# A change to a kernel

A Trainium2 kernel in raw Bass. Each change is traced through the code before it is run; then its result is given, and at the end why.

## The inputs

From the reference program:

~~~python
D_MODEL = 1024
BATCH = 1
SEQ = 256
DEPTH = 2
DEC_BATCH = 8
DEC_SEQ = 1
PAST_LEN = 2048
PAGE_SIZE = 128
MIX_WIDTH = D_MODEL
HG_WIDTH = MIX_WIDTH // 2
HG_HEADS = 4
HG_DK = HG_WIDTH // HG_HEADS
HG_DV = HG_DK
POOL_WIDTH = MIX_WIDTH - HG_WIDTH
POOL_WINDOWS = (2, 4, 8, 16)
POOL_GROUPS = len(POOL_WINDOWS)
POOL_GROUP_W = POOL_WIDTH // POOL_GROUPS
POOL_BUF = max(POOL_WINDOWS) - 1
IN_WIDTH = 4 * HG_WIDTH + POOL_WIDTH
CHUNK = 64
D_FF = 2816
N_EXPERTS = 8
TOP_K = 2
D_FF_E = 1408
N_DENSE = (DEPTH + 1) // 2
N_MOE = DEPTH // 2
EPS = 1e-6
kernel_name = "hgrn2_pool_hybrid_decoder_step"
_drawn_inputs = setup_inputs
def setup_inputs(seed: int = 0) -> dict:
    key = jax.random.key(seed)
    ks = jax.random.split(key, 24)
    f32 = jnp.float32
    def nrm(k, shape, scale):
        return jax.random.normal(k, shape, f32) * scale
    return {
        "x_prompt": nrm(ks[0], (BATCH, SEQ, D_MODEL), 1.0),
        "x_sample": nrm(ks[1], (DEC_BATCH, DEC_SEQ, D_MODEL), 1.0),
        "state_hgrn": nrm(ks[2], (DEPTH, DEC_BATCH, HG_HEADS, HG_DK, HG_DV), 0.5),
        "state_pool": nrm(ks[3], (DEPTH, DEC_BATCH, POOL_BUF, POOL_WIDTH), 1.0),
        "lb_logits": nrm(ks[4], (DEPTH, HG_WIDTH), 0.5),
        "norm_mix": 1.0 + nrm(ks[5], (DEPTH, D_MODEL), 0.02),
        "w_in": nrm(ks[6], (DEPTH, D_MODEL, IN_WIDTH), D_MODEL ** -0.5),
        "w_o": nrm(ks[7], (DEPTH, MIX_WIDTH, D_MODEL), MIX_WIDTH ** -0.5),
        "hg_norm": 1.0 + nrm(ks[8], (DEPTH, HG_WIDTH), 0.02),
        "pool_w": nrm(ks[9], (DEPTH, POOL_GROUPS, POOL_GROUP_W, POOL_GROUP_W), POOL_GROUP_W ** -0.5),
        "pool_scale": 1.0 + nrm(ks[10], (DEPTH, POOL_WIDTH), 0.1),
        "norm_ffn": 1.0 + nrm(ks[11], (DEPTH, D_MODEL), 0.02),
        "ffn_w_gate": nrm(ks[12], (N_DENSE, D_MODEL, D_FF), D_MODEL ** -0.5),
        "ffn_w_up": nrm(ks[13], (N_DENSE, D_MODEL, D_FF), D_MODEL ** -0.5),
        "ffn_w_down": nrm(ks[14], (N_DENSE, D_FF, D_MODEL), D_FF ** -0.5),
        "router": nrm(ks[15], (N_MOE, D_MODEL, N_EXPERTS), D_MODEL ** -0.5),
        "moe_w_gate": nrm(ks[16], (N_MOE, N_EXPERTS, D_MODEL, D_FF_E), D_MODEL ** -0.5),
        "moe_w_up": nrm(ks[17], (N_MOE, N_EXPERTS, D_MODEL, D_FF_E), D_MODEL ** -0.5),
        "moe_w_down": nrm(ks[18], (N_MOE, N_EXPERTS, D_FF_E, D_MODEL), D_FF_E ** -0.5),
        "norm_final": 1.0 + nrm(ks[19], (D_MODEL,), 0.02),
    }
def setup_inputs(seed=0):
    import zlib
    import numpy as np
    out = dict(_drawn_inputs(seed))
    spreads = {}
    factors = {'hg_norm': 4.005, 'norm_final': 8.009, 'norm_ffn': 3.549}
    for name, (base, spread) in spreads.items():
        noise = np.random.default_rng([zlib.crc32(name.encode()), seed]).standard_normal(out[name].shape)
        drawn = base * np.exp(spread * noise) if base else spread * noise
        out[name] = __import__('jax').numpy.asarray(drawn.astype(out[name].dtype))
    for name, factor in factors.items():
        out[name] = (out[name] * factor).astype(out[name].dtype)
    return out
~~~

## The kernel

This version passes the check below. Parts that the changes do not touch are left out, as marked.

~~~python
import concourse.bass as bass
from concourse import mybir
from contextlib import ExitStack
D_MODEL = 1024
SEQ = 256
DEC = 8
DEPTH = 2
T = SEQ + DEC
KT = D_MODEL // 128
HEADS = 4
HG_WIDTH = HEADS * 128
IN_WIDTH = 5 * HG_WIDTH
POOL_BUF = 15
WINDOWS = (2, 4, 8, 16)
D_FF = 2816
FT = D_FF // 128
N_EXPERTS = 8
D_FF_E = 1408
FE = D_FF_E // 128
EPS = 1e-6
CAP = 128
SEG = 128
ROWS = T // 3
TOKEN_TILES = ((0, ROWS), (ROWS, ROWS), (2 * ROWS, ROWS))
LAST_PROMPT = SEQ - 2 * ROWS
LEVELS = (1, 2, 4, 8, 16, 32, 64)
PAD = 16
C_IDENT, C_ONES, C_BEFORE, C_IOTA = 0, 128, 256, 384
C_MASK = 512
C_CORR = C_MASK + 128 * (1 + len(LEVELS))
C_PICK = C_CORR + 4 * PAD
C_LOWER = C_PICK + 4 * DEC
C_COLS = C_LOWER + N_EXPERTS * N_EXPERTS
V_MIX, V_FFN, V_FINAL, V_LB, V_HG, V_POOL = 0, 16, 32, 40, 48, 56
V_COLS = 64
RING = 4
PASSES = []
# ... lines 38 to 42 left out
PASS = {p[0]: p for p in PASSES}
GROUPS = (0, 1, 3, 2, 4)
# ... lines 45 to 48 left out
LAST_UNIT = _n
RAW_RING = 9
SPLIT_RING = 4
HEAD_UNITS = 2 * KT
TURN_UNITS = 2 * KT + FE
LOAD_AHEAD = 3
def build_program(nc, a, o):
# ... lines 56 to 58 left out
    ALU = mybir.AluOpType
    ACT = mybir.ActivationFunctionType
    AX = mybir.AxisListType
    ds = bass.ds
    ctx = ExitStack()
    with ctx:
        def sb(name, shape, dt=f32):
            return ctx.enter_context(nc.sbuf_tensor("sb_" + name, shape, dt))
        def sem(name):
            return ctx.enter_context(nc.semaphore(name))
# ... lines 69 to 71 left out
        before = consts[:, C_BEFORE:C_BEFORE + 128]
# ... lines 73 to 109 left out
        def at(name, shape, offset, dt=f32):
            size = 4
            for n in shape[1:]:
                size *= n
            assert arena_base + offset + size <= arena_end, (name, arena_base + offset + size - arena_end)
            return nc.alloc_sbuf_tensor_at("at_" + name, shape, dt, offset=arena_base + offset)
# ... lines 116 to 151 left out
        slot_hot = at("slot_hot", [128, N_EXPERTS, T], 65536, f32r)
# ... lines 153 to 173 left out
        h_saved = nc.dram_tensor("h_saved", (128, KT * T), f32).ap()
        bank = [ctx.enter_context(nc.psum_tensor(f"bank{i}", [128, 512], f32)) for i in range(8)]
# ... lines 176 to 203 left out
        router_in = sem("router_in"); logits_zeroed = sem("logits_zeroed"); routed = sem("routed"); route = sem("route"); route_exp = sem("route_exp")
        placed = sem("placed"); hot = sem("hot"); hot_turned = sem("hot_turned"); hot_copied = sem("hot_copied")
        logits_scaled = sem("logits_scaled"); tokens_turned = sem("tokens_turned"); rstd_turned = sem("rstd_turned")
        head_full = [sem(f"head_full{i}") for i in range(RING)]
        h_turned = sem("h_turned"); h_hi_done = sem("h_hi_done"); h_lo_done = sem("h_lo_done"); h_out = sem("h_out")
        gathered = sem("gathered"); packed_hi = sem("packed_hi"); packed_lo = sem("packed_lo"); gate_slots = sem("gate_slots")
        moe_full = [sem(f"moe_full{i}") for i in range(RAW_RING)]
        moe_hi = sem("moe_hi"); moe_lo = sem("moe_lo"); moe_used = sem("moe_used")
# ... lines 212 to 216 left out
        def unit_source(name, it, s):
            layer = int(name[-1])
            units = {"in": a["in_units"], "out": a["out_units"], "ffn_up": a["up_units"], "ffn_down": a["down_units"]}[name[:-1]][layer]
            return units[ds(RING * it + s, 1)].rearrange("a p k n -> p (a k) n")
        def wait_x(eng, version, kt):
            if version == 0:
                eng.wait_ge(x_in[kt // 2], 16)
            elif version in (1, 3):
                eng.wait_ge(bank_read, WO0[(version - 1) // 2] + kt + 1)
            else:
                eng.wait_ge(bank_read, DN0 + 2 * kt + 2)
        TURN = [("gate", 1, k) for k in range(KT)] + [("down", 0, k) for k in range(FE)] + [("up", 1, k) for k in range(KT)]
        SIDE = slice(288, 288 + HEADS * DEC)
        HG_SUMS = ((5, slice(0, HEADS * SEG), slice(0, SEG)), (6, slice(0, HEADS * DEC), slice(SEQ, T)), (4, slice(0, HEADS * SEG), slice(SEG, SEQ)))
        PIECES = ((0, 512), (512, 512), (1024, 384))
        CHOSEN, GAP, HALVED, ROUTED = 8, 16, 24, 27
        SQUARED = [0] + [4 + n * (2 * KT - 1) for n in range(4)]
        NORM_SUMS = ((3, 0), (4, 0), (4, 1))
        def in_bank(layer, it, s):
            return s + RING if layer == 0 and it == 1 else s
        def gather_bank(n):
            return n if n < 4 else 6 + n % 2
        def raw_slot(j, turn):
            return j % RING if turn is None else (j + RING) % RAW_RING
        def wait_raw(eng, j, turn):
            if turn is None:
                eng.wait_ge(head_full[j % RING], 16 * (j // RING + 1))
            else:
                eng.wait_ge(moe_full[raw_slot(j, turn)], 16 * (TURN_UNITS // RAW_RING * turn + j // RAW_RING + 1))
        block = ctx.enter_context(nc.Block())
        @block.sync
        def _(sp):
            for i in range(KT // 2):
                sp.dma_start(xT[:, 2 * i:2 * i + 2, :], a["x_cols"][:, 2 * i:2 * i + 2, :]).then_inc(x_in[i], 16)
            def load_state(layer):
                for i in range(4):
                    sp.dma_start(state[:, 2 * i:2 * i + 2, :, :], a["state_cols"][layer, :, 2 * i:2 * i + 2, :, :]).then_inc(state_in, 16)
            for name, n0, units, kts in PASSES:
                def load(it, s, check=True):
                    if check:
                        sp.wait_ge(lo_done, n0 + 4 * it + s - 3)
                    sp.dma_start(raw[s][:, 0:kts, :], unit_source(name, it, s)).then_inc(raw_full[s], 16)
# ... lines 259 to 287 left out
            def load_e(j, e, kind, k, turn=None):
                u = j if turn is None else HEAD_UNITS + TURN_UNITS * turn + j
                slot_n = raw_slot(j, turn)
                if turn is None and j < RING:
# ... lines 292 to 294 left out
                elif turn == 0 and j < RAW_RING - RING:
                    sp.wait_ge(packed_lo, 16)
                    sp.wait_ge(tail_out, 64)
                    sp.wait_ge(final_out, 32)
# ... lines 299 to 303 left out
                sp.dma_start(dst, src).then_inc((head_full if turn is None else moe_full)[slot_n], 16)
            for j in range(HEAD_UNITS):
                load_e(j, 0, ("gate", "up")[j // KT], j % KT)
            for e in range(N_EXPERTS - 1):
# ... lines 308 to 333 left out
        def _(gp):
# ... lines 335 to 342 left out
            def square_tile(version, out, kt):
                if kt == 0:
                    gp.wait_ge(summed, version)
                wait_x(gp, version, kt)
                n = SQUARED[version] + 2 * kt
                dst = out[:, kt, :] if kt == 0 else out[:, 1 + kt % 2, :]
                gp.tensor_tensor(dst, xT[:, kt, :], xT[:, kt, :], ALU.mult).then_inc(squared, 1)
                if kt:
                    gp.wait_ge(squared, n)
                    gp.tensor_tensor(out[:, 0, :], out[:, 0, :], dst, ALU.add).then_inc(squared, 1)
            def square_x(version, out):
                for kt in range(KT):
                    square_tile(version, out, kt)
            for layer in range(DEPTH):
                L = layer
# ... lines 358 to 368 left out
                def decay_state(h):
                    gp.wait_ge(state_in, 64 * (L + 1))
                    fs = proj[:, 1, h, SEQ:T].unsqueeze(2).broadcast_to([128, DEC, 128])
                    gp.tensor_tensor(state[:, :, h, :], state[:, :, h, :], fs, ALU.mult).then_inc(state_decayed, 1)
# ... lines 373 to 419 left out
        def _(act):
            act.dma_start(vecs[:, :], a["vecs"]).then_inc(vecs_in, 16)
            act.dma_start(raw[0][:, 0:KT, :], unit_source("in0", 0, 0)).then_inc(raw_full[0], 16)
            def split(s, k, n, kts, guard=True):
                act.wait_ge(raw_full[s], 16 * (k + 1))
                if guard:
                    act.wait_ge(unit_used, n - 3)
                act.activation(w_hi[s][:, 0:kts, :], raw[s][:, 0:kts, :], ACT.Copy).then_inc(hi_done, 1)
            def weight_pass(name, body, unroll=False, peel=False):
                i = [p[0] for p in PASSES].index(name)
# ... lines 430 to 466 left out
            def scale_x(version, kt):
                col = (V_MIX, V_FFN, V_MIX + KT)[version]
                wait_x(act, version, kt)
                tile = lambda t: t[:, kt, :] if isinstance(kt, int) else t[:, ds(kt, 1), :].rearrange("p a t -> p (a t)")
                gain = vecs[:, col + kt:col + kt + 1] if isinstance(kt, int) else vecs[:, ds(col + kt, 1)]
                act.activation(tile(act_hi), tile(xT), ACT.Copy, scale=gain).then_inc(norm_hi, 1)
            def inverse_root(nth, b=4):
                act.wait_ge(summed, nth + 1)
                act.activation(root[:, :], bank[b][:, 0:T], ACT.Ln, scale=1.0 / D_MODEL, bias=eps[:, :]).then_inc(rooted, 1)
                act.wait_ge(rooted, nth + 1)
                act.activation(rstd[:, :], root[:, :], ACT.Exp, scale=-0.5).then_inc(rstd_done, 1)
            act.wait_ge(eps_set, 1)
            for layer in range(DEPTH):
                L = layer
# ... lines 481 to 502 left out
                def exp_level(j):
                    half = (LEVELS + (SEG,))[j]
                    act.wait_ge(diff_done, 8 * L + j + 1)
                    d = diff[j % 2][:, :, :].rearrange("p h (n t) -> p (h n) t", t=2 * half)
                    right = d if half < SEG else decay[:, :, :].rearrange("p h (n t) -> p (h n) t", t=2 * half)
                    act.activation(d[:, :, 0:half], d[:, :, 0:half], ACT.Exp, scale=-1.0).then_inc(diff_exp, 1)
                    act.activation(d[:, :, half:], right[:, :, half:], ACT.Exp).then_inc(diff_exp, 1)
                ACT_LEVELS = {(3, 1): 0, (3, 2): 1, (3, 3): 2, (4, 0): 3, (4, 1): 4, (4, 2): 5, (4, 3): 6}
                weight_pass(f"in{L}", mixer_step, unroll=True)
                split(3, WO0[L] // 4, WO0[L] + 3, KT)
                def put(i):
                    act.wait_ge(scored, 17 * L + i + 1)
                    src = bank[4 + i % 4][:, :].rearrange("p (h t) -> p h t", h=HEADS)
                    if i == 16:
                        act.activation(scores_x[:, :, :], src, ACT.Copy).then_inc(scores_put, 1)
                        return
                    act.wait_ge(scores_taken, 12 * (L + 1))
                    half = LEVELS[i // 2 - 1]
                    for s0 in range(0, SEG, 2 * half):
                        t = slice(s0 + half, s0 + 2 * half)
                        done = act.activation(scores[s0:s0 + half, i % 2, :, t], src[s0:s0 + half, :, t], ACT.Copy)
                    done.then_inc(scores_put, 1)
                def square_heads(k, src):
                    act.activation(hgo_sq[:, :, HG_SUMS[k][2]], src, ACT.Square).then_inc(hgo_squared, 1)
                for i in range(2):
                    act.wait_ge(v_turned, 2 * L + i + 1)
                    act.activation(values[:, i, :], bank[i][:, :], ACT.Copy).then_inc(v_copied, 1)
                put(12)
                put(13)
# ... lines 532 to 556 left out
                for h in range(HEADS):
                    act.wait_ge(hgo_scaled, 16 * L + 12 + h + 1)
                    act.activation(mix_hi[:, h, :], hg_tmp[:, h, :], ACT.Copy).then_inc(mix_hi_done, 1)
                for i in range(2):
                    act.wait_ge(kdec_turned, 2 * L + i + 1)
                    act.activation(kdecT[:, i, :], bank[6 + i][:, :], ACT.Copy).then_inc(kdec_copied, 1)
                def copy_final():
                    act.wait_ge(final_state, L + 1)
                    act.activation(new_state[:, :, :], bank[6][:, :].rearrange("p (h v) -> p h v", h=HEADS), ACT.Copy).then_inc(final_copied, 1)
                def copy_tail():
                    act.wait_ge(tail_turned, L + 1)
                    act.activation(pool_tail[:, :], bank[7][0:POOL_BUF + DEC, :], ACT.Copy).then_inc(tail_copied, 1)
                def multiply_kv(b):
                    act.wait_ge(v_spread, 8 * L + b + 1)
                    if b >= 2:
                        act.wait_ge(state_done, 8 * L + b - 1)
                    for h in range(HEADS):
                        done = act.activation(outer[:, b % 2, h, :], bank[4 + b % 2][:, 128 * h:128 * (h + 1)], ACT.Copy,
                                              scale=keys[:, h, SEQ + b:SEQ + b + 1])
                    done.then_inc(outer_done, 1)
                def out_step(it, s):
                    if (it, s) == (0, 1):
                        copy_final()
                    if 4 * it + s and L == 0:
                        scale_x(1, 4 * it + s - 1)
                    if (it, s) == (0, 2):
                        copy_tail()
                    if 4 * it + s:
                        multiply_kv(4 * it + s - 1)
# ... lines 586 to 589 left out
                if layer == 0:
                    inverse_root(1, 7)
                    def ffn_step(it, s):
                        if s == 0 and isinstance(it, int) and it == 0:
                            return
                        it, s = (it, s - 1) if s else (it - 1, RING - 1)
                        i = s // 2
# ... lines 597 to 601 left out
                        else:
                            act.wait_ge(ffn_mult, 2 * it + i + 1)
                            act.activation(ffn_hi[:, ds(2 * it + i, 1), :].rearrange("p a t -> p (a t)"), gate_act[i][:, :], ACT.Copy).then_inc(ffn_hi_done, 1)
                    weight_pass("ffn_up0", ffn_step, peel=True)
                    ffn_step(FT // 2, 0)
                    def down_step(it, s):
                        if s >= 2:
                            scale_x(2, 2 * it + s - 2)
                    weight_pass("ffn_down0", down_step)
            def split_e(j, kts_cols, turn=None):
                u = j if turn is None else HEAD_UNITS + TURN_UNITS * turn + j
                wait_raw(act, j, turn)
                if turn is None and j < SPLIT_RING:
                    act.wait_ge(unit_used, LAST_UNIT)
                else:
                    act.wait_ge(moe_used, u - SPLIT_RING + 1)
                act.activation(w_hi[u % SPLIT_RING][:, 0:kts_cols, :], raw_e[raw_slot(j, turn)][:, 0:kts_cols, :], ACT.Copy).then_inc(moe_hi, 1)
            def round_packed(n):
                q, d = n // 4, n % 4
                act.wait_ge(gathered, n + 1)
                act.activation(packed[:, 2 * q:2 * q + 2, 0, 256 * d:256 * (d + 1)].rearrange("p e (d s) -> p e d s", d=2),
                               bank[gather_bank(n)][:, :].rearrange("p (d e s) -> p e d s", d=2, e=2), ACT.Copy).then_inc(packed_hi, 1)
            split_e(0, FE)
            inverse_root(3, 7)
            act.wait_ge(scaled_done, KT)
            act.dma_start(h_saved, scaled_m[:, :, :].rearrange("p k t -> p (k t)")).then_inc(h_out, 16)
            split_e(1, FE)
            act.wait_ge(rstd_turned, 1)
            for i, (_, rows) in enumerate(TOKEN_TILES):
                for c in range(2):
                    act.wait_ge(h_turned, 2 * i + c + 1)
                    act.activation(h_hi[0:rows, i, 512 * c:512 * (c + 1)], bank[(0, 1, 2, 3, 4, 6)[2 * i + c]][0:rows, :], ACT.Copy, scale=rstd_tok[0:rows, i:i + 1]).then_inc(h_hi_done, 1)
            act.wait_ge(route, GAP)
            act.activation(tops[:, 1, :], tops[:, 1, :], ACT.Exp).then_inc(route_exp, 1)
            act.wait_ge(state_out, 32)
            def silu_gate(e, u):
                act.wait_ge(moe_used, u)
                if e:
                    act.wait_ge(hid_turned, 3 * e)
                for p, (c0, width) in enumerate(PIECES):
                    act.activation(act_e[:, c0:c0 + width], bank[p][:, 0:width], ACT.Silu).then_inc(gate_silu, 1)
            def round_hidden(e):
                for p, (c0, width) in enumerate(PIECES):
                    act.wait_ge(hid_turned, 3 * e + p + 1)
                    act.activation(hid_hi[:, c0 // 128:(c0 + width) // 128, :], bank[3 + p][:, 0:width].rearrange("p (a b) -> p a b", b=128), ACT.Copy).then_inc(hid_hi_done, 1)
            def round_result(e, u):
                act.wait_ge(moe_used, u)
                for c in range(2):
                    act.activation(packed[:, ds(e, 1), 0, 512 * c:512 * (c + 1)].rearrange("p a n -> p (a n)"), bank[6 + c][:, :], ACT.Copy,
                                   scale=slot_gate[:, ds(e, 1)]).then_inc(y_hi_done, 1)
            for n in range(4):
                round_packed(n)
            for j in range(2, HEAD_UNITS + LOAD_AHEAD):
                if j < HEAD_UNITS:
                    split_e(j, FE)
                else:
                    split_e(j - HEAD_UNITS, FE, turn=0)
                at = j - LOAD_AHEAD
                if 0 <= at < N_EXPERTS:
                    act.wait_ge(hot_turned, at + 1)
                    act.activation(slot_hot[:, at, :], bank[3 + (at + 1) % 2][:, 0:T], ACT.Copy).then_inc(hot_copied, 1)
                if 0 <= at < 12:
                    round_packed(4 + at)
                if at == KT:
                    silu_gate(0, KT)
            act.wait_ge(y_lo_done, 1)
            def turn_e(e, last):
                base = HEAD_UNITS + TURN_UNITS * e
                for j, (kind, _, k) in enumerate(TURN):
                    ahead = j + LOAD_AHEAD
                    if ahead < TURN_UNITS:
                        split_e(ahead, FE if TURN[ahead][0] != "down" else KT, turn=e)
                    else:
                        split_e(ahead - TURN_UNITS, KT if last else FE, turn=e + 1)
                    if j == 5:
                        round_hidden(e)
                    if j == KT + 1:
                        silu_gate(e + 1, base + KT)
                    if j == KT + FE + 1:
                        round_result(e, base + KT + FE)
# ... lines 682 to 684 left out
            round_hidden(N_EXPERTS - 1)
            for j in range(LOAD_AHEAD, FE):
                split_e(j, KT, turn=N_EXPERTS - 1)
            round_result(N_EXPERTS - 1, HEAD_UNITS + TURN_UNITS * (N_EXPERTS - 1) + FE)
            act.wait_ge(route, ROUTED)
            n_rows = act.value_load(longest_i[0:1, 0:1])
# ... lines 691 to 706 left out
            for i, (_, rows) in enumerate(TOKEN_TILES):
                act.wait_ge(turned, i + 1)
                act.activation(y_rows[0:rows, i, 0:512], bank[i][0:rows, :], ACT.Copy, scale=rstd_tok[0:rows, i:i + 1]).then_inc(y_left, 1)
        @block.vector
        def _(dve):
# ... lines 712 to 733 left out
            def split(s, n, kts):
                dve.wait_ge(hi_done, n + 1)
                dve.tensor_tensor(w_lo[s][:, 0:kts, :], raw[s][:, 0:kts, :], w_hi[s][:, 0:kts, :].bitcast(f32), ALU.subtract).then_inc(lo_done, 1)
# ... lines 737 to 740 left out
                def step(it, last):
                    for s in range(RING):
                        n = n0 + 4 * it + s
                        if s == 0 and name[:3] == "out" and it == 0:
                            pass
                        elif s == 0:
                            split(3, n + 3, kts)
                        elif not last:
                            split(s - 1, n + 3, kts)
                        elif i + 1 < len(PASSES):
                            split(s - 1, PASSES[i + 1][1] + s - 1, PASSES[i + 1][3])
                        body(it, s)
# ... lines 753 to 767 left out
            def scale_x(version, kt):
                col = (V_MIX, V_FFN, V_MIX + KT)[version]
                dve.wait_ge(norm_hi, KT * version + kt + 1)
                tile = lambda t: t[:, kt, :] if isinstance(kt, int) else t[:, ds(kt, 1), :].rearrange("p a t -> p (a t)")
                gain = vecs[:, col + kt:col + kt + 1] if isinstance(kt, int) else vecs[:, ds(col + kt, 1)]
                dve.scalar_tensor_tensor(tile(act_lo), tile(xT), gain, tile(act_hi).bitcast(f32), ALU.mult, ALU.subtract).then_inc(norm_lo, 1)
            for layer in range(DEPTH):
                L = layer
# ... lines 776 to 822 left out
                def take(i):
                    dve.wait_ge(scored, 17 * L + i + 1)
                    src = bank[4 + i % 4][:, :].rearrange("p (h t) -> p h t", h=HEADS)
                    if i >= 2:
                        dve.wait_ge(scores_taken, 12 * L + i - 1)
                    else:
                        dve.wait_ge(tables_in, 16)
                        dve.wait_ge(scores_zeroed, L + 1)
                    mask = consts[:, C_MASK + 128 * (i // 2):C_MASK + 128 * (i // 2 + 1)].bitcast(i32)
                    dve.copy_predicated(scores[:, i % 2, :, :], mask.unsqueeze(1).broadcast_to([128, HEADS, SEG]), src).then_inc(scores_taken, 1)
                def scale_heads(src, tok):
                    for h in range(HEADS):
                        dve.scalar_tensor_tensor(hg_tmp[:, h, tok], src[:, h, :], vecs[:, V_HG + 4 * L + h:V_HG + 4 * L + h + 1],
                                                 proj[:, 3, h, tok], ALU.mult, ALU.mult).then_inc(hgo_scaled, 1)
# ... lines 837 to 891 left out
                def scale_m(kt):
                    wait_x(dve, 3, kt)
                    dve.tensor_scalar(scaled_m[:, kt, :], xT[:, kt, :], vecs[:, V_FFN + KT + kt:V_FFN + KT + kt + 1], None, ALU.mult).then_inc(scaled_done, 1)
                def out_step(it, s):
                    kt = 4 * it + s
                    dve.wait_ge(unit_used, WO0[L] + kt + 1)
                    dve.tensor_tensor(xT[:, kt, :], bank[s][:, 0:T], xT[:, kt, :], ALU.add).then_inc(bank_read, 1)
                    if kt and L == 0:
                        scale_x(1, kt - 1)
                    if kt and L == 1:
                        scale_m(kt - 1)
# ... lines 903 to 905 left out
                    def ffn_step(it, s):
                        i = s // 2
                        n = GU0 + 4 * it + s
                        dve.wait_ge(unit_used, n + 1)
                        out = (gate_in, up_in)[s % 2][i]
                        dve.wait_ge(rstd_done, 2)
                        dve.tensor_tensor(out[:, :], bank[s][:, 0:T], rstd[:, :], ALU.mult).then_inc(bank_read, 1)
                        if s % 2:
                            dve.wait_ge(gate_done, 2 * it + i + 1)
                            dve.wait_ge(bank_read, n + 1)
                            dve.tensor_tensor(gate_act[i][:, :], gate_act[i][:, :], up_in[i][:, :], ALU.mult).then_inc(ffn_mult, 1)
                    weight_pass("ffn_up0", ffn_step)
                    def down_step(it, s):
                        if s % 2:
                            dve.wait_ge(unit_used, DN0 + 4 * it + s + 1)
                            col = xT[:, ds(2 * it + s // 2, 1), :].rearrange("p a t -> p (a t)") if not isinstance(it, int) else xT[:, 2 * it + s // 2, :]
                            dve.tensor_tensor(col, bank[s - 1][:, 0:T], col, ALU.add).then_inc(bank_read, 2)
                        if s >= 2:
                            scale_x(2, 2 * it + s - 2)
                    weight_pass("ffn_down0", down_step)
            scale_m(KT - 1)
            def split_e(j, kts_cols, turn=None):
                u = j if turn is None else HEAD_UNITS + TURN_UNITS * turn + j
                dve.wait_ge(moe_hi, u + 1)
                hi, lo = w_hi[u % SPLIT_RING][:, 0:kts_cols, :], w_lo[u % SPLIT_RING][:, 0:kts_cols, :]
                dve.tensor_tensor(lo, raw_e[raw_slot(j, turn)][:, 0:kts_cols, :], hi.bitcast(f32), ALU.subtract).then_inc(moe_lo, 1)
            def rest_of_tokens(n):
                i, c = n // 2, n % 2
                rows = TOKEN_TILES[i][1]
                dve.wait_ge(h_hi_done, n + 1)
                dve.scalar_tensor_tensor(h_lo[0:rows, i, 512 * c:512 * (c + 1)], bank[(0, 1, 2, 3, 4, 6)[n]][0:rows, :], rstd_tok[0:rows, i:i + 1],
                                         h_hi[0:rows, i, 512 * c:512 * (c + 1)].bitcast(f32), ALU.mult, ALU.subtract).then_inc(h_lo_done, 1)
            def rest_of_packed(n):
                q, d = n // 4, n % 4
                dve.wait_ge(packed_hi, n + 1)
                view = [packed[:, 2 * q:2 * q + 2, half, 256 * d:256 * (d + 1)].rearrange("p e (d s) -> p e d s", d=2) for half in range(2)]
                dve.tensor_tensor(view[1], bank[gather_bank(n)][:, :].rearrange("p (d e s) -> p e d s", d=2, e=2), view[0].bitcast(f32), ALU.subtract).then_inc(packed_lo, 1)
            split_e(0, FE)
            dve.wait_ge(rstd_done, 4)
            dve.wait_ge(routed, 1)
# ... lines 946 to 951 left out
            def step_of(ins, last=True):
                ins.then_inc(route, 1)
                steps[0] += 1
                if last:
                    dve.wait_ge(route, steps[0])
# ... lines 957 to 985 left out
            def mark_slots(e0, e1):
                for i, (_, rows) in enumerate(TOKEN_TILES):
                    shape = [rows, e1 - e0, CAP]
                    dve.tensor_tensor(token_hot[0:rows, i, e0:e1, :], iota[0:rows, :].unsqueeze(1).broadcast_to(shape),
                                      slot[0:rows, i, e0:e1].unsqueeze(2).broadcast_to(shape), ALU.is_equal).then_inc(hot, 1)
            mark_slots(0, 2)
            for n in (4, 5):
# ... lines 993 to 997 left out
            step_of(dve.tensor_tensor(tops[:, 3, :], tops[:, 1, :], tops[:, 2, :], ALU.mult))
            per = [128, 3, N_EXPERTS]
            step_of(dve.tensor_tensor(gates[:, :, :], first[:, :, :], tops[:, 2, :].unsqueeze(2).broadcast_to(per), ALU.mult), last=False)
            step_of(dve.tensor_tensor(second[:, :, :], second[:, :, :], tops[:, 3, :].unsqueeze(2).broadcast_to(per), ALU.mult))
            step_of(dve.tensor_tensor(gates[:, :, :], gates[:, :, :], second[:, :, :], ALU.add))
            step_of(dve.tensor_copy(gate_parts[:, :, :, 0], gates[:, :, :]))
            step_of(dve.tensor_tensor(gate_parts[:, :, :, 1], gates[:, :, :], gate_parts[:, :, :, 0].bitcast(f32), ALU.subtract), last=False)
            step_of(dve.tensor_reduce(longest[:, :], bank[7][:, 24:32], AX.X, ALU.max))
            step_of(dve.tensor_copy(longest_i[:, :], longest[:, :]), last=False)
            step_of(dve.scalar_tensor_tensor(over[0:ROWS, :, :], slot[0:ROWS, :, :], float(CAP), gates[0:ROWS, :, :], ALU.is_ge, ALU.mult))
            assert steps[0] == ROUTED, steps[0]
            dve.wait_ge(unit_used, LAST_UNIT)
            for n in range(4):
                rest_of_packed(n)
            split_e(1, FE)
            def gate_up(e, u):
                dve.wait_ge(moe_used, u)
                for p, (c0, width) in enumerate(PIECES):
                    dve.wait_ge(gate_silu, 3 * e + p + 1)
                    dve.tensor_tensor(act_e[:, c0:c0 + width], bank[3 + p][:, 0:width], act_e[:, c0:c0 + width], ALU.mult).then_inc(act_done, 1)
            def rest_of_hidden(e):
                for p, (c0, width) in enumerate(PIECES):
                    dve.wait_ge(hid_hi_done, 3 * e + p + 1)
                    ks = slice(c0 // 128, (c0 + width) // 128)
                    dve.tensor_tensor(hid_lo[:, ks, :], bank[3 + p][:, 0:width].rearrange("p (a b) -> p a b", b=128), hid_hi[:, ks, :].bitcast(f32), ALU.subtract).then_inc(hid_lo_done, 1)
            def rest_of_result(e):
                for c in range(2):
                    dve.wait_ge(y_hi_done, 2 * e + c + 1)
                    hi, lo = (packed[:, ds(e, 1), half, 512 * c:512 * (c + 1)].rearrange("p a n -> p (a n)") for half in range(2))
                    dve.scalar_tensor_tensor(lo, bank[6 + c][:, :], slot_gate[:, ds(e, 1)], hi.bitcast(f32), ALU.mult, ALU.subtract).then_inc(y_lo_done, 1)
            for j in range(2, HEAD_UNITS + LOAD_AHEAD):
                if j < HEAD_UNITS:
                    split_e(j, FE)
                else:
                    split_e(j - HEAD_UNITS, FE, turn=0)
                if j == 3:
                    dve.wait_ge(gate_slots, 1)
                    dve.tensor_reduce(slot_gate[:, :], bank[5][:, 0:2 * N_EXPERTS].rearrange("p (e s) -> p e s", s=2), AX.X, ALU.add).then_inc(y_lo_done, 1)
                if 0 <= j - LOAD_AHEAD < 12:
                    rest_of_packed(4 + j - LOAD_AHEAD)
            def turn_e(e, last):
                for j in range(TURN_UNITS):
                    ahead = j + LOAD_AHEAD
                    if j == 0:
                        gate_up(e, HEAD_UNITS + TURN_UNITS * e)
                    if ahead < TURN_UNITS:
                        split_e(ahead, FE if TURN[ahead][0] != "down" else KT, turn=e)
                    else:
                        split_e(ahead - TURN_UNITS, KT if last else FE, turn=e + 1)
                    if j == 5:
                        rest_of_hidden(e)
                    if j == KT + FE + 1:
                        rest_of_result(e)
            for e in range(N_EXPERTS - 2):
                turn_e(e, False)
            turn_e(N_EXPERTS - 2, True)
            gate_up(N_EXPERTS - 1, HEAD_UNITS + TURN_UNITS * (N_EXPERTS - 1))
            rest_of_hidden(N_EXPERTS - 1)
            for j in range(LOAD_AHEAD, FE):
                split_e(j, KT, turn=N_EXPERTS - 1)
            rest_of_result(N_EXPERTS - 1)
            for kt in range(KT):
# ... lines 1060 to 1094 left out
        def _(pe):
            def sum_squares(nth, square, b):
                pe.wait_ge(squared, SQUARED[nth + 1])
                pe.matmul(bank[b][:, 0:T], ones, square[:, 0, :], start=True, stop=True).then_inc(summed, 1)
# ... lines 1099 to 1131 left out
            for layer in range(DEPTH):
                L = layer
# ... lines 1134 to 1136 left out
                def score(i, left, right):
                    if i == 16:
                        pe.wait_ge(scores_put, 5 * L + 1)
                    elif i >= 4:
                        pe.wait_ge(scores_taken, 12 * L + i - 3)
                    for h in range(HEADS):
                        mm = pe.matmul(bank[4 + i % 4][:, 128 * h:128 * (h + 1)], left(h), right(h), start=True, stop=True)
                    mm.then_inc(scored, 1)
# ... lines 1145 to 1160 left out
                def spread(b):
                    if b >= 2:
                        pe.wait_ge(outer_done, 8 * L + b - 1)
                    for h in range(HEADS):
                        mm = pe.matmul(bank[4 + b % 2][:, 128 * h:128 * (h + 1)], v[:, h, SEQ + b:SEQ + b + 1].broadcast_to([128, 128]), ident,
                                       start=True, stop=True)
                    mm.then_inc(v_spread, 1)
                PE_LEVELS = {(3, 1): -1, (3, 2): 0, (3, 3): 1, (4, 0): 2, (4, 1): 3, (4, 2): 4, (4, 3): 5}
                def between(it, s):
                    if (it, s) in PE_LEVELS:
                        score_level(PE_LEVELS[(it, s)])
                def sample_head(h):
                    pe.wait_ge(state_decayed, 4 * L + h + 1)
                    for b in range(DEC):
                        c = SIDE.start + DEC * h + b
                        mm = pe.matmul(bank[2][:, c:c + 1], state[:, b, h, :], q[:, h, SEQ + b:SEQ + b + 1], start=True, stop=True)
                    mm.then_inc(sampled, 1)
                def sums_beside(it, s):
                    if (it, s) == (0, (2, 0)[L]):
                        if L == 0:
                            pe.wait_ge(consts_in, 16)
                        sum_squares(2 * L, square, (7, 4)[L])
                def first_operand(c):
                    pe.wait_ge(norm_lo, c + 1)
# ... lines 1185 to 1222 left out
                def sum_heads(k):
                    n, cols, tok = HG_SUMS[k]
                    pe.wait_ge(hgo_squared, 3 * L + k + 1)
                    pe.matmul(bank[n][:, cols], ones, hgo_sq[:, :, tok], start=True, stop=True).then_inc(hgo_summed, 1)
# ... lines 1227 to 1237 left out
                def out_part(s, ks):
                    for k in ks:
                        if s == 0 and k < HEADS:
                            pe.wait_ge(mix_lo_done, 4 * L + k + 1)
                        for n, (w, x) in enumerate(((w_hi, mix_hi), (w_hi, mix_lo), (w_lo, mix_hi))):
                            mm = pe.matmul(bank[s][:, 0:T], w[s][:, k, :], x[:, k, :], start=(k == HEADS and n == 0),
                                           stop=(k == HEADS - 1 and n == 2))
                    return mm
# ... lines 1246 to 1256 left out
                def route_tile(kt):
                    if kt == 0:
                        pe.wait_ge(final_copied, L + 1)
                        pe.wait_ge(router_in, 16)
                    pe.wait_ge(scaled_done, kt + 1)
                    mm = pe.matmul(bank[6][0:N_EXPERTS, 0:T], router[:, kt, :], scaled_m[:, kt, :], start=(kt == 0), stop=(kt == KT - 1))
                    if kt == KT - 1:
                        mm.then_inc(routed, 1)
# ... lines 1265 to 1293 left out
                    def sums_beside(it, s):
                        if s == 0:
                            sum_squares(1, square_w, 7)
# ... lines 1297 to 1315 left out
                    for ii, (_, r) in enumerate(TOKEN_TILES):
                        for jj in range(ii):
                            pe.matmul(bank[7][:, 8 * ii:8 * (ii + 1)], ones[0:r, :], chosen[0:r, jj, :], start=(jj == 0), stop=False)
                        pe.matmul(bank[7][:, 8 * ii:8 * (ii + 1)], before[0:r, :], chosen[0:r, ii, :], start=(ii == 0), stop=True)
                    for ii, (_, r) in enumerate(TOKEN_TILES):
                        mm = pe.matmul(bank[7][:, 24:32], ones[0:r, :], chosen[0:r, ii, :], start=(ii == 0), stop=(ii == 2))
                    mm.then_inc(placed, 1)
                for k in range(4):
                    mm = pe.transpose(bank[(0, 1, 2, 3, 4, 6)[n]][0:rows, 128 * k:128 * (k + 1)], scaled_m[:, 4 * c + k, t0:t0 + rows], ident)
                mm.then_inc(h_turned, 1)
            def gather(n):
                q, d = n // 4, n % 4
                if n >= 6:
                    pe.wait_ge(packed_lo, n - 1)
                for dd in range(2):
                    kt = 2 * d + dd
                    for m in range(6):
                        i, part = m // 2, (h_hi, h_lo)[m % 2]
                        rows = TOKEN_TILES[i][1]
                        mm = pe.matmul(bank[gather_bank(n)][:, 256 * dd:256 * (dd + 1)], part[0:rows, i, 128 * kt:128 * (kt + 1)],
                                       token_hot[0:rows, i, 2 * q:2 * q + 2, :].rearrange("p e s -> p (e s)"), start=(m == 0), stop=(m == 5))
                mm.then_inc(gathered, 1)
            def turn_hot(e):
                if e >= 2:
                    pe.wait_ge(hot_copied, e - 1)
                for i, (t0, rows) in enumerate(TOKEN_TILES):
                    mm = pe.transpose(bank[3 + (e + 1) % 2][:, t0:t0 + rows], token_hot[0:rows, i, e, :].bitcast(f32), ident[0:rows, 0:rows])
                mm.then_inc(hot_turned, 1)
            pe.wait_ge(hot, 3)
            pe.wait_ge(h_lo_done, 6)
            for n in range(4):
                gather(n)
            def unit_e(kind, k, j, e, turn=None):
                u = j if turn is None else HEAD_UNITS + TURN_UNITS * turn + j
                pe.wait_ge(moe_lo, u + 1)
                hi, lo = (t[u % SPLIT_RING][:, :, :].rearrange("p a b -> p (a b)") for t in (w_hi, w_lo))
                if kind == "down":
                    s_hi, s_lo, last, first_bank, pieces = hid_hi[:, k, :], hid_lo[:, k, :], FE - 1, 6, ((0, 512), (512, 512))
                else:
                    s_hi, s_lo = (packed[:, e, half, CAP * k:CAP * (k + 1)] for half in range(2))
                    last, first_bank, pieces = KT - 1, 0 if kind == "gate" else 3, PIECES
                for n, (s, w) in enumerate(((s_hi, hi), (s_hi, lo), (s_lo, hi))):
                    for p, (c0, width) in enumerate(pieces):
                        mm = pe.matmul(bank[first_bank + p][:, 0:width], s, w[:, c0:c0 + width], start=(k == 0 and n == 0),
                                       stop=(k == last and n == 2))
                mm.then_inc(moe_used, 1)
            def turn_hidden(e):
                for p, (c0, width) in enumerate(PIECES):
                    pe.wait_ge(act_done, 3 * e + 3)
                    for k in range(width // 128):
                        mm = pe.transpose(bank[3 + p][:, 128 * k:128 * (k + 1)], act_e[:, c0 + 128 * k:c0 + 128 * (k + 1)], ident)
                    mm.then_inc(hid_turned, 1)
            pe.wait_ge(packed_lo, 4)
            for j in range(HEAD_UNITS):
                if j == KT:
                    pe.wait_ge(hot_copied, N_EXPERTS)
                    pe.wait_ge(y_lo_done, 1)
                unit_e(("gate", "up")[j // KT], j % KT, j, 0)
                if j == 0:
                    pe.wait_ge(hot, 6)
                    pe.wait_ge(route, HALVED)
                    for e in range(N_EXPERTS):
                        for i, (_, rows) in enumerate(TOKEN_TILES):
                            mm = pe.matmul(bank[5][:, 2 * e:2 * e + 2], token_hot[0:rows, i, e, :], gate_parts[0:rows, i, e, :], start=(i == 0), stop=(i == 2))
                    mm.then_inc(gate_slots, 1)
                if j < N_EXPERTS:
                    turn_hot(j)
                if j < 12:
                    gather(4 + j)
            def turn_e(e):
                for j, (kind, ahead, k) in enumerate(TURN):
                    if kind == "gate" and k == 0:
                        pe.wait_ge(gate_silu, 3 * e + 3)
                        pe.wait_ge(packed_lo, 16)
                    if kind == "gate" and k == KT // 2:
                        turn_hidden(e)
                    if kind == "down" and k == 0:
                        pe.wait_ge(hid_lo_done, 3 * e + 3)
                        pe.wait_ge(y_lo_done, 2 * e + 1)
                    unit_e(kind, k, j, e + ahead, turn=e)
            for e in range(N_EXPERTS - 1):
                turn_e(e)
            last = N_EXPERTS - 1
            def scatter(e, kt):
                for half in range(2):
                    mm = pe.matmul(bank[kt][:, 0:T], packed[:, e, half, 128 * kt:128 * (kt + 1)], slot_hot[:, e, :],
                                   start=(e == 0 and half == 0), stop=(e == last and half == 1))
                return mm
            pe.wait_ge(gate_silu, 3 * N_EXPERTS)
            pe.wait_ge(y_lo_done, 2 * last + 1)
# ... lines 1406 to 1446 left out
            def sum_token_squares(i, kt):
                t0, rows = TOKEN_TILES[i]
                b, c = NORM_SUMS[i]
                return pe.matmul(bank[b][0:rows, c:c + 1], square_f[:, kt, t0:t0 + rows], ones[:, 0:1], start=(kt == 0), stop=(kt == KT - 1))
            pe.wait_ge(moe_added, KT)
            for c in range(2):
# ... lines 1453 to 1486 left out
_OUTS = [("y_prompt", (1, SEQ, D_MODEL)), ("y_sample", (DEC, 1, D_MODEL)), ("new_hgrn_prompt", (DEPTH, 128, HEADS, 128)),
         ("new_hgrn_sample", (DEPTH, 128, DEC, HEADS, 128)), ("new_pool_prompt", (DEPTH, 1, POOL_BUF, HG_WIDTH)),
         ("new_pool_sample", (DEPTH, DEC, POOL_BUF, HG_WIDTH))]
def weight_units(w, columns):
    import numpy as np
    depth, rows, _ = w.shape
    blocks = w.reshape(depth, rows // 128, 128, -1, 128)
    return np.ascontiguousarray(blocks[:, :, :, columns, :].transpose(0, 3, 2, 1, 4))
# ... lines 1495 to 1514 left out
def arrange(results):
    import numpy as np
    prompt = results["new_hgrn_prompt"].transpose(0, 2, 1, 3)[:, None]
    sample = results["new_hgrn_sample"].transpose(0, 2, 3, 1, 4)
    return (results["y_prompt"], results["y_sample"], np.ascontiguousarray(prompt), np.ascontiguousarray(sample),
            results["new_pool_prompt"], results["new_pool_sample"])
def kernel(**inputs):
    import concourse.bacc as bacc
    from concourse.bass_utils import run_bass_kernel_spmd
    nc = bacc.Bacc("TRN2", target_bir_lowering=False, num_devices=1)
    arrays = layouts(inputs)
    launched = {f"in_{n}_dram": x for n, x in arrays.items()}
    a = {n: nc.dram_tensor(f"in_{n}_dram", x.shape, mybir.dt.float32, kind="ExternalInput").ap() for n, x in arrays.items()}
    o = {n: nc.dram_tensor(f"out_{n}_dram", s, mybir.dt.float32, kind="ExternalOutput").ap() for n, s in _OUTS}
    build_program(nc, a, o)
    r = run_bass_kernel_spmd(nc, [launched], core_ids=[0])
    return arrange({n: r.results[0][f"out_{n}_dram"] for n, _ in _OUTS})
~~~

## The check

Each version is built for the chip and then run in the instruction-level simulator with its race detector on. The run must end, and the outputs must be finite and agree with the reference within bounds. A version can fail by a data race, a semaphore race, a deadlock, NaN or inf, wrong values, a read of memory that it has not written, or a refusal by the build. The simulator fills memory that was never written with NaN and refuses most reads of bytes that still belong to an earlier tile.

## Change 1, to the kernel above

~~~diff
--- before.py
+++ after.py
@@ -235,7 +235,7 @@
         def in_bank(layer, it, s):
             return s + RING if layer == 0 and it == 1 else s
         def gather_bank(n):
-            return n if n < 4 else 6 + n % 2
+            return (0, 1, 2, 3, 6)[n % 5]
         def raw_slot(j, turn):
             return j % RING if turn is None else (j + RING) % RAW_RING
         def wait_raw(eng, j, turn):
@@ -649,19 +649,20 @@
                 for c in range(2):
                     act.activation(packed[:, ds(e, 1), 0, 512 * c:512 * (c + 1)].rearrange("p a n -> p (a n)"), bank[6 + c][:, :], ACT.Copy,
                                    scale=slot_gate[:, ds(e, 1)]).then_inc(y_hi_done, 1)
-            for n in range(4):
+            for n in range(16):
                 round_packed(n)
-            for j in range(2, HEAD_UNITS + LOAD_AHEAD):
+                if n in (4, 8):
+                    split_e(1 + n // 4, FE)
+            for j in range(4, HEAD_UNITS + LOAD_AHEAD):
                 if j < HEAD_UNITS:
                     split_e(j, FE)
                 else:
                     split_e(j - HEAD_UNITS, FE, turn=0)
                 at = j - LOAD_AHEAD
-                if 0 <= at < N_EXPERTS:
-                    act.wait_ge(hot_turned, at + 1)
-                    act.activation(slot_hot[:, at, :], bank[3 + (at + 1) % 2][:, 0:T], ACT.Copy).then_inc(hot_copied, 1)
-                if 0 <= at < 12:
-                    round_packed(4 + at)
+                for e in (0, 1) if at == 1 else (at,):
+                    if e < N_EXPERTS:
+                        act.wait_ge(hot_turned, e + 1)
+                        act.activation(slot_hot[:, e, :], bank[3 + (e + 1) % 2][:, 0:T], ACT.Copy).then_inc(hot_copied, 1)
                 if at == KT:
                     silu_gate(0, KT)
             act.wait_ge(y_lo_done, 1)
@@ -1007,9 +1008,11 @@
             step_of(dve.scalar_tensor_tensor(over[0:ROWS, :, :], slot[0:ROWS, :, :], float(CAP), gates[0:ROWS, :, :], ALU.is_ge, ALU.mult))
             assert steps[0] == ROUTED, steps[0]
             dve.wait_ge(unit_used, LAST_UNIT)
-            for n in range(4):
+            split_e(1, FE)
+            for n in range(16):
                 rest_of_packed(n)
-            split_e(1, FE)
+                if n in (4, 8):
+                    split_e(1 + n // 4, FE)
             def gate_up(e, u):
                 dve.wait_ge(moe_used, u)
                 for p, (c0, width) in enumerate(PIECES):
@@ -1025,16 +1028,14 @@
                     dve.wait_ge(y_hi_done, 2 * e + c + 1)
                     hi, lo = (packed[:, ds(e, 1), half, 512 * c:512 * (c + 1)].rearrange("p a n -> p (a n)") for half in range(2))
                     dve.scalar_tensor_tensor(lo, bank[6 + c][:, :], slot_gate[:, ds(e, 1)], hi.bitcast(f32), ALU.mult, ALU.subtract).then_inc(y_lo_done, 1)
-            for j in range(2, HEAD_UNITS + LOAD_AHEAD):
+            for j in range(4, HEAD_UNITS + LOAD_AHEAD):
                 if j < HEAD_UNITS:
                     split_e(j, FE)
                 else:
                     split_e(j - HEAD_UNITS, FE, turn=0)
-                if j == 3:
+                if j == 4:
                     dve.wait_ge(gate_slots, 1)
                     dve.tensor_reduce(slot_gate[:, :], bank[5][:, 0:2 * N_EXPERTS].rearrange("p (e s) -> p e s", s=2), AX.X, ALU.add).then_inc(y_lo_done, 1)
-                if 0 <= j - LOAD_AHEAD < 12:
-                    rest_of_packed(4 + j - LOAD_AHEAD)
             def turn_e(e, last):
                 for j in range(TURN_UNITS):
                     ahead = j + LOAD_AHEAD
@@ -1325,8 +1326,8 @@
                 mm.then_inc(h_turned, 1)
             def gather(n):
                 q, d = n // 4, n % 4
-                if n >= 6:
-                    pe.wait_ge(packed_lo, n - 1)
+                if n >= 5:
+                    pe.wait_ge(packed_lo, n - 4)
                 for dd in range(2):
                     kt = 2 * d + dd
                     for m in range(6):
@@ -1344,6 +1345,9 @@
             pe.wait_ge(hot, 3)
             pe.wait_ge(h_lo_done, 6)
             for n in range(4):
+                gather(n)
+            pe.wait_ge(hot, 6)
+            for n in range(4, 16):
                 gather(n)
             def unit_e(kind, k, j, e, turn=None):
                 u = j if turn is None else HEAD_UNITS + TURN_UNITS * turn + j
@@ -1365,14 +1369,13 @@
                     for k in range(width // 128):
                         mm = pe.transpose(bank[3 + p][:, 128 * k:128 * (k + 1)], act_e[:, c0 + 128 * k:c0 + 128 * (k + 1)], ident)
                     mm.then_inc(hid_turned, 1)
-            pe.wait_ge(packed_lo, 4)
+            pe.wait_ge(packed_lo, 16)
             for j in range(HEAD_UNITS):
                 if j == KT:
                     pe.wait_ge(hot_copied, N_EXPERTS)
                     pe.wait_ge(y_lo_done, 1)
                 unit_e(("gate", "up")[j // KT], j % KT, j, 0)
                 if j == 0:
-                    pe.wait_ge(hot, 6)
                     pe.wait_ge(route, HALVED)
                     for e in range(N_EXPERTS):
                         for i, (_, rows) in enumerate(TOKEN_TILES):
@@ -1380,8 +1383,6 @@
                     mm.then_inc(gate_slots, 1)
                 if j < N_EXPERTS:
                     turn_hot(j)
-                if j < 12:
-                    gather(4 + j)
             def turn_e(e):
                 for j, (kind, ahead, k) in enumerate(TURN):
                     if kind == "gate" and k == 0:
~~~

### Trace

1. Hunks in order.
- `gather_bank`: gathers go from banks 0-3 then 6/7 to the cycle (0,1,2,3,6).
- ACT: all 16 `round_packed` run together, with `split_e(2)` after n=4 and `split_e(3)` after n=8. The later loop starts at j=4, and at=1 copies both `slot_hot` 0 and 1.
- DVE: `split_e(1)` moves ahead of the 16 `rest_of_packed`, and `split_e(2)`, `split_e(3)` are placed inside. The loop starts at 4 and the `slot_gate` reduce moves to j=4.
- PE `gather`: the wait is `packed_lo >= n-4` from n=5.
- PE: `hot >= 6` and gathers 4..15 now precede the units.
- PE: the entry wait becomes `packed_lo >= 16`.
- PE: the old `hot` wait and the interleaved gathers are removed.

2. Gather banks by hand.
- n=0..15 gives 0,1,2,3,6,0,1,2,3,6,0,1,2,3,6,0.
- n=5 reuses bank 0 of n=0 and waits `packed_lo >= 1`, which is `rest_of_packed(0)` complete.
- n=9 reuses bank 6 of n=4 and waits 5. n=15 reuses bank 0 of n=10 and waits 11.
- `rest_of_packed(n)` waits `packed_hi >= n+1` before its own read, so its increment also follows ACT's read of that bank. Both readers are finished, and neither a bank collision nor an overwritten sum arises.

3. First use of each bank.
- Banks 0,1,2,3,4,6 held the token transposes, whose last DVE read gives `h_lo_done` 6. PE waits for that before gather 0, and each DVE read waited on `h_hi_done`, so ACT's reads are covered too.
- Bank 6 for gather 4 is therefore free without a `packed_lo` wait; its older router logits precede the transpose put there.
- Bank 7 still holds the counts read by `tensor_reduce(longest...)`. No gather writes it now. Its next printed writer is the down unit, after `hid_lo_done`, which DVE raises much later in its stream.

4. Accumulation bits. Each gather fills two column halves of a bank one after the other, each with start at m=0. The second start clears the bits of the bank, as the Trainium skill's PSUM page states, but the first half is already complete and its data stays. The values are sound.

5. Could gather 4 read `token_hot` for experts 2,3 before it is written? `mark_slots(0, 2)` gives `hot` 3. The remaining `mark_slots` is in left-out DVE lines 993-997, since none follows in the printed stream. PE waits `hot >= 6` ahead of gather 4, the value the old code required before it. The tokens are covered by `h_lo_done` 6. Closed.

6. Deadlock in the gather phase.
- PE gathers 0-3 and then needs `hot` 6, which DVE raises before its packed work. ACT passes `route >= GAP` and performs the exponential before `round_packed(0)`.
- DVE then reaches ROUTED, waits `unit_used`, and `split_e(1)` waits `moe_hi >= 2`. ACT's `split_e(1)` stands before the token rounding, so it is satisfied.
- n=4: ACT rounds and then splits unit 2, waiting `head_full[2]` at 16 and `unit_used`. DVE rests n=4 and then waits `moe_hi >= 3`.
- n=8: ACT `split_e(3)` gives `moe_hi` 4, and DVE waits for 4. Neither split needs `moe_used`, because j < 4. Head loads 0-3 use distinct raw slots.
- PE reaches `packed_lo` 16 without any unit having run. No cycle.

7. Split counting: ACT runs 0,1,2,3, then 4..15, then turn 0 units 0,1,2 (j=16,17,18). DVE follows the same order. Unit 4 reuses slot 0 and waits `moe_used >= 1`; unit 18 waits 15. Every unit is split once.

8. Hot turns.
- PE runs unit 0, gate slots, `turn_hot(0)` into bank 4, unit 1, `turn_hot(1)` into bank 3, then unit 2, and `turn_hot(2)` waits `hot_copied >= 1`.
- ACT at j=4: `split_e(4)` needs `moe_used` 1, then it waits `hot_turned` 1 and 2. Neither transpose needs a copy, and units 0 and 1 are already split. It raises `hot_copied` to 2.
- j=5: `split_e(5)` needs `moe_used` 2; then `hot_turned` 3 needs unit 2, also already split. Middle: j=7, at=4 waits `hot_turned` 5, where `turn_hot(4)` needs `hot_copied` 3; at=3 has made 4.
- Last: j=10, at=7 makes `hot_copied` 8. PE's j=8 wait is met, because ACT's splits up to 10 need only `moe_used` 7. At at=8, `e < N_EXPERTS` is false and `silu_gate(0, KT)` runs once.
- Bank 3 held gather 13, whose reads are covered by `packed_lo` 16. Closed.

9. `slot_gate`: DVE at j=4 splits unit 4, then waits `gate_slots` 1, which PE raises after unit 0. `y_lo_done` becomes 1, and PE needs it at j=8. The bank 5 read thus precedes the up units. PE retains `route >= HALVED` for `gate_parts`.

10. Meaning of `packed_lo` 16.
- SP's first turn-0 loads wait `packed_lo` 16. Earlier that value implied every `turn_hot` and the gate-slot matmuls had run; now it arrives before unit 0. Could a load into raw slots 4..8 overwrite `token_hot`, if they share bytes, while PE still transposes it?
- SP issues `for j in range(HEAD_UNITS)` first. Head load 15 goes into raw slot 3, last held by unit 11. The exact wait is in left-out `load_e` lines, but slot reuse requires unit 11's DVE split, `moe_lo` 12.
- That needs ACT's split 11 (j=11), after the j=10 body, which waited `hot_turned` 8. `gate_slots` was waited by DVE at j=4, before its split 11 as well. All `token_hot` readers precede the turn-0 loads. Closed through that chain, with its one link unprinted.

11. Earlier writes of `packed` for experts 2..7.
- `packed` is 8*2*1024*4 = 65536 bytes per partition. Formerly n>=4 followed unit 0 and hence `packed_lo` 4 and ROUTED. Now ACT can write expert 2 while DVE is in its last routing steps.
- Could `gates`, `second` or `over` share those bytes? Their placement is left out, so it is not asserted. `gate_parts` has to live until the gate-slot matmuls, which now follow all `packed` writes; its placement is unprinted too.
- The printed guards `state_out` 32, `unit_used` LAST_UNIT and `scaled_done` all still precede every write.

12. Operand legality: the changed calls use the same operand shapes and engines. The ternary inside `for e in` parses and `e` is an integer. PE units wait `packed_lo` 16, a superset of the old 4, and expert 0 needs only n=0..3.

13. Weighing: no printed line gives a fault. The riskiest points are the weaker `packed_lo` 16 guard on `token_hot`, closed by ACT's `hot_turned` 8 wait before split 11 and the head-load order, and the earlier `packed` writes, whose neighbours in memory are not shown. The forecast is a pass, with a data race as the remaining risk.

Verdict before the run: it passes the check (chance of passing: 80 in 100).

### Result

The version passed the check. It also gave the right result on a Trainium2 chip.

## Why change 1 passed

A near version failed with a data race:

~~~text
PsumBankConflict: PSUM bank conflict (core 0): PE WRITE(bank7) and the earlier DVE READ(bank7) both use PSUM bank 7, partitions 0-31, and nothing orders them: the earlier instruction is DVE instruction #485 and engine PE is only synchronized with DVE instructions through #476.
Prior Instruction I-3697 : DVE TensorReduce out=[dt.float32@sb_longest_set:[[1, 128], [1, 1]]] in=[dt.float32@bank7_set+24:[[512, 128], [1, 8]]] op=AluOpType.max axis=AxisListType.X  update:S[route]++1
[cut]
~~~

From that version to this one:

~~~diff
--- before.py
+++ after.py
@@ -236,5 +236,5 @@
             return s + RING if layer == 0 and it == 1 else s
         def gather_bank(n):
-            return (0, 1, 2, 3, 6, 7)[n % 6]
+            return (0, 1, 2, 3, 6)[n % 5]
         def raw_slot(j, turn):
             return j % RING if turn is None else (j + RING) % RAW_RING
@@ -1327,6 +1327,6 @@
             def gather(n):
                 q, d = n // 4, n % 4
-                if n >= 6:
-                    pe.wait_ge(packed_lo, n - 5)
+                if n >= 5:
+                    pe.wait_ge(packed_lo, n - 4)
                 for dd in range(2):
                     kt = 2 * d + dd
~~~

The easiest place to break was bank 7. DVE's `tensor_reduce(longest[:, :], bank[7][:, 24:32], ...)` runs late in routing, and this change moves gathers 4 to 15 ahead of unit 0.

The near version cycled `(0, 1, 2, 3, 6, 7)[n % 6]`, so gather 5 wrote bank 7. Its guard began at `n >= 6`, leaving gather 5 without a `packed_lo` wait. Its latest printed wait on DVE was `hot >= 6`, likely the message's #476. The message names the reduce, DVE #485, as the unordered reader. The PE write is gather 5: the only other gather in bank 7 is gather 11, which waits `packed_lo >= 6`, raised after the routing steps.

The original kernel also put gather 5 in bank 7, but `pe.wait_ge(packed_lo, 4)` stood before the units. DVE raises that count only after the routing steps, and `step_of` waits for the reduce.

Here `(0, 1, 2, 3, 6)[n % 5]` keeps gathers off bank 7. Its next printed PE writer is the down unit, behind `packed_lo >= 16` and `hid_lo_done`. Bank 6 is free for gather 4 through `h_lo_done >= 6`. Each reuse from n=5 waits `packed_lo >= n - 4`, the release of gather n-5.

The rule comes from the message and the PSUM page: two engines' accesses to one bank and quadrant must be ordered.

The trace in hindsight. The forecast was right. Step 3 decided it: it named the `longest` reduce as bank 7's reader and recorded that "No gather writes it now". Step 2's reuse counts recount correctly: gather 5 waits 1, gather 9 waits 5, gather 15 waits 11. 

Step 13 ranked `token_hot` and `packed` as the riskiest points; the near run shows that bank 7 was the place that broke. Step 5 rested on an unprinted `mark_slots` call, step 10 on an unprinted `load_e` wait, and step 11 on unprinted placements. The simulator pass settles those doubts for the checker; the chip run shows a correct result but does not prove the ordering.

To carry over. When work moves ahead of a wait, list the other engine's last reads of every PSUM bank it writes. The first use of each bank in a new rotation needs its own ordering, since a reuse guard such as `n >= 6` does not cover it.
